# A change to a kernel

A Trainium2 kernel in raw Bass. Each change is traced through the code before it is run; then its result is given, and at the end why.

## The inputs

From the reference program:

~~~python
D_MODEL = 1024
BATCH = 1
SEQ = 512
DEPTH = 1
MLA_HEADS = 8
MLA_NOPE = 64
MLA_ROPE = 32
MLA_V = 64
MLA_Q_LORA = 512
MLA_KV_LORA = 256
DIL_HEADS = 8
DIL_HEAD_DIM = 64
DIL_PATTERNS = ((128, 1), (512, 4), (2048, 16))
DIL_WIDTH = DIL_HEADS * DIL_HEAD_DIM
MIX_WIDTH = MLA_HEADS * MLA_V + DIL_WIDTH
IN_COLS = MLA_Q_LORA + MLA_KV_LORA + MLA_ROPE + 3 * DIL_WIDTH
SPLITS = (MLA_Q_LORA,
          MLA_Q_LORA + MLA_KV_LORA,
          MLA_Q_LORA + MLA_KV_LORA + MLA_ROPE,
          MLA_Q_LORA + MLA_KV_LORA + MLA_ROPE + DIL_WIDTH,
          MLA_Q_LORA + MLA_KV_LORA + MLA_ROPE + 2 * DIL_WIDTH)
D_FF = 2816
CONV_WIDTH = 3
ROPE_THETA = 10000.0
EPS = 1e-6
Q_BLOCK = 128
NEG_INF = -1e30
N_META = 16
SSM_WIDTH = 1024
SSM_GROUP = 16
SSM_GROUPS = SSM_WIDTH // SSM_GROUP
SSM_STATE = 64
DT_MIN = 1e-3
DT_MAX = 1e-1
HGRN_WIDTH = 1024
HGRN_HEAD_DIM = 128
HGRN_HEADS = HGRN_WIDTH // HGRN_HEAD_DIM
HGRN_CHUNK = 16
_drawn_inputs = setup_inputs
def setup_inputs(seed=0):
    out = dict(first_inputs(seed))
    for name, value in second_inputs(seed + 1).items():
        if name != "x":
            out[name + "_2"] = value
    return out
def setup_inputs(seed=0):
    import zlib
    import numpy as np
    out = dict(_drawn_inputs(seed))
    spreads = {}
    factors = {'g_mix_norm': 8.0,
     'g_q_lat': 8.0,
     'g_kv_lat': 8.0,
     'g_mla_q_nope': 8.0,
     'g_mla_q_pe': 8.0,
     'g_mla_k_nope': 8.0,
     'g_mla_k_pe': 8.0,
     'g_dil_q': 8.0,
     'g_dil_k': 8.0,
     'g_ffn_norm': 2.914,
     'b_conv': 7.138,
     'mix_norm_g_2': 3.794,
     'ssm_lambda_re_2': 64.0,
     'ssm_lambda_im_2': 26.2,
     'ssm_log_dt_2': 27.784,
     'ssm_b_re_2': 36.216,
     'ssm_b_im_2': 36.768,
     'ssm_c_re_2': 37.024,
     'ssm_c_im_2': 36.824,
     'hgrn_norm_g_2': 26.353,
     'ffn_norm_g_2': 12.32,
     'conv_b_2': 25.539,
     'final_norm_g_2': 8.117}
    for name, (base, spread) in spreads.items():
        noise = np.random.default_rng([zlib.crc32(name.encode()), seed]).standard_normal(out[name].shape)
        drawn = base * np.exp(spread * noise) if base else spread * noise
        out[name] = __import__('jax').numpy.asarray(drawn.astype(out[name].dtype))
    for name, factor in factors.items():
        out[name] = (out[name] * factor).astype(out[name].dtype)
    return out
~~~

## The kernel

This version passes the check below. Parts that the changes do not touch are left out, as marked.

~~~python
from contextlib import ExitStack
import numpy as np
import concourse.bass as bass
from concourse import mybir
ALU = mybir.AluOpType
ACT = mybir.ActivationFunctionType
F32 = mybir.dt.float32
F32R = mybir.dt.float32r
I32 = mybir.dt.int32
P = 128
D = 1024
KD = D // P
META = 16
SEQ = 512
T1, T2 = SEQ, META + SEQ
# ... lines 16 to 20 left out
LC = 8
NC5 = T2 // LC
SG, SH, SP = 64, 16, 64
PAIRS = SG // 2
BP, NB5 = 4, 8
CK = 16
NCK = T2 // CK
NB32 = NCK // 2
NB64 = NCK // 4
HEADS = 8
HD = 64
RD = 32
QL, KVL = 512, 256
# ... lines 34 to 57 left out
def host_constants():
# ... lines 59 to 78 left out
    mla = [np.zeros((P, P))] * 3 + [tri]
# ... lines 80 to 82 left out
    chunk = ((p[:, None] // 16 == p[None] // 16) & (p[:, None] <= p[None])) * 1.0
# ... lines 84 to 88 left out
    return np.concatenate([ident, ones, misc, b64, b32, rot(64), rot(32)] + mla + dil + [chunk],
                          axis=1).astype(np.float32)
CONST = {n: i * P for i, n in enumerate(["ident", "ones", "misc", "b64", "b32", "r64", "r32", "mla", "_m1",
                                         "_m2", "_m3", "dil", "_d1", "_d2", "_d3", "chunk"])}
NCONST = len(CONST) * P
# ... lines 94 to 136 left out
def make_plan():
# ... lines 138 to 160 left out
    p.gemm("og", 8)
    p.gemm("gb", 8)
# ... lines 163 to 170 left out
SPILLED = ["q", "f", "ga", "og", "gb"]
FFN_ORDER = [("up", 0, 16), ("up", 1, 16), ("down", 0, 8), ("up", 2, 12), ("down", 1, 8), ("down", 2, 8)]
def emit(nc, A, out):
# ... lines 174 to 176 left out
    with ctx:
        def sem(name):
            return ctx.enter_context(nc.semaphore(name))
        base = -(-nc.sbuf_base // 64) * 64
        end = nc.sbuf_usable_end
        def at(name, shape, off, dt=F32):
            n = 4 * int(np.prod(shape[1:]))
            assert base + off + n <= end, (name, base + off + n - end)
            return nc.alloc_sbuf_tensor_at(name, shape, dt, offset=base + off)
# ... lines 186 to 202 left out
        ZUO = o
        zu = at("zu", [P, NZU, T2], o)
        o += 4 * NZU * T2
        SQO = o
# ... lines 207 to 216 left out
        qodd = at("qodd", [P, HEADS // 2, T1], ZREG)
        kodd = at("kodd", [P, HEADS // 2, T1], ZREG + 16384)
        o += 8 * KD * T2
        FREE = o
# ... lines 221 to 238 left out
        posi = at("posi", [P, T1], TAB + 12288, I32)
# ... lines 240 to 242 left out
        asum = {g: at(f"asum{g}", [P, D], b) for g, b in ((2, TAB + 8192), (3, ZUO + 8192), (4, TAB + 8192), (5, TAB + 12288))}
        rtp = at("rtp", [P, 2, T1], TAB + 8192 + 4096)
        ring = [[at(f"ring{n}{i}", [P, D], b + 4096 * i) for i in range(RING)] for n, b in enumerate((FREE + 16384, ZUO))]
# ... lines 246 to 251 left out
        row = 4 * T2
        U5 = at("U5", [P, SG, NC5], FREE)
        Y5 = at("Y5", [P, SG, NC5], FREE)
        S5 = at("S5", [P, PAIRS, 2, NC5 + 1], FREE + R8)
        MC = FREE + R8 + 4 * PAIRS * 2 * (NC5 + 1)
        uD = [at(f"uD{i}", [P, LC, NC5], MC + row * i) for i in range(4)]
        WC = [at(f"WC{i}", [P, BP, 2, (LC + 1) * SH], MC + 4608 * i) for i in range(2)]
        TT = [at("TT0", [P, 2 * BP, P], MC + 9216), at("TT1", [P, 2 * BP, P], SQO)]
        tw = at("tw", [P, BP, (LC + 1) * SH], MC + 13312)
        MD = FREE + 50688
        XE = [at(f"XE{i}", [P, BP, 2, P], MD + 4096 * i) for i in range(2)]
        tx = at("tx", [P, BP, P], MD + 8192)
        xt = at("xt", [P, BP, P], MD + 10240)
        WE = [at(f"WE{i}", [P, BP, 2, P], MD + 12288 + 4096 * i) for i in range(4)]
        K16 = [at(f"K{i}", [SH, 2 * BP, P], MD + 20480 + 4096 * i) for i in range(2)]
# ... lines 267 to 272 left out
        tv = at("tv", [P, BP, (LC + 1) * SH], MP + 10496)
# ... lines 274 to 276 left out
        dtmp = at("dtmp", [SH, 2 * BP, SH], MP + 15872)
        crow = at("crow", [P, 2, 4, P], ZUO)
        pta = at("pta", [P, 512], ZUO)
        ptb = at("ptb", [P, 512], ZUO + 2048)
        braw = at("braw", [P, 2, PAIRS, SH], ZUO + 4096)
        s5row = at("s5row", [PAIRS, 3, P], ZUO + 8192)
        drow = at("drow", [SG, SH], ZUO + 9728)
        dtrow = at("dtrow", [PAIRS, 2], ZUO + 9792)
        u_dram = nc.dram_tensor("u_scratch", (KD, P, LC, NC5), F32, kind="Internal").ap()
        y_dram = nc.dram_tensor("y_scratch", (KD, P, LC, NC5), F32, kind="Internal").ap()
# ... lines 287 to 293 stand in the diff
        QH = at("QH", [P, KD, T2], FREE + R8)
        yblo = at("yblo", [P, KD, T2], FREE + R8, F32R)
        KH = at("KH", [P, KD, T2], FREE + 2 * R8)
        ybhi = at("ybhi", [P, KD, T2], FREE + 2 * R8, F32R)
        Vt = at("Vt", [P, TB2, D], MD)
        yahi = at("yahi", [P, KD, T2], MD, F32R)
        ME = MD + 20480
        LF = at("LF", [P, KD, T2], ME)
        Sg = [at(f"Sg{i}", [P, NB64, P], ME + 8192 * i) for i in range(2)]
        mrg = at("mrg", [P, KD, T2], ME)
        ko = at("ko", [P, 4, P], ME + R8)
        sT = [at(f"sT{i}", [P, TB2, P], ME + R8 + 2048 + 2560 * i) for i in range(2)]
        ogt = [at(f"ogt{i}", [P, T2], ME + R8 + row * i) for i in range(4)]
        dec = at("dec", [P, KD, NCK], SQO)
        dec2 = at("dec2", [P, KD, NB32], SQO + 4 * KD * NCK)
        dpair = at("dpair", [P, KD, NB64, 2], SQO + 4 * KD * (NCK + NB32))
        dquad = at("dquad", [P, KD, NB64, 4], 4 * CONST["mla"] + row)
        kout = at("kout", [P, T2], RSO)
        gat = [at(f"gat{i}", [P, T2], ZUO + row * i) for i in range(2)]
        gtile = [at(f"gtile{i}", [P, T2], b) for i, b in enumerate((SQO, SQO + row, RSO))]
# ... lines 314 to 316 left out
        ps = ctx.enter_context(nc.psum_tensor("ps", [P, 8, 512], F32))
        def const(name, rows=P, n=P):
            return cst[0:rows, CONST[name]:CONST[name] + n]
        def col(name, k=0, rows=slice(0, P)):
# ... lines 321 to 330 left out
        def late_pair(ap):
            return ap.rearrange("p (c r t) -> p c r t", r=2, t=2 * CK)[:, :, 1, :]
        def second(ap):
            return ap.rearrange("p (c r t) -> p c r t", r=2, t=CK)[:, :, 1, :]
# ... lines 335 to 373 left out
        u5_in = bulk_in[6:8]
        ys_out = sem("ys_out")
        xe_done, xe_t, we_done, e_mm, e_done = sem("xe_done"), sem("xe_t"), sem("we_done"), sem("e_mm"), sem("e_done")
        scan_t, scan_u, scan_done, tt_zero = sem("scan_t"), sem("scan_u"), sem("scan_done"), sem("tt_zero")
        wc_done, k_mm, k_out, k_done, y_mm, y_done = (sem("wc_done"), sem("k_mm"), sem("k_out"), sem("k_done"),
                                                      sem("y_mm"), sem("y_done"))
        tt_in = [sem("tt_in0"), sem("tt_in1")]
        yT_in, gelu_done, yhi_done, ylo_done, ya_done = (sem("yT_in"), sem("gelu_done"), sem("yhi_done"),
                                                         sem("ylo_done"), sem("ya_done"))
# ... lines 383 to 389 stand in the diff
                                                         sem("o_mm"), sem("o_done"))
        osq_done, ostat_mm, oln_done, ors_done, on_done = (sem("osq_done"), sem("ostat_mm"), sem("oln_done"),
                                                           sem("ors_done"), sem("on_done"))
        og_done, ybhi_done, yblo_done, yahi_done, yalo_done = (
            sem("og_done"), sem("ybhi_done"), sem("yblo_done"), sem("yahi_done"), sem("yalo_done"))
        mrg_done, mrghi_done, mrglo_done = sem("mrg_done"), sem("mrghi_done"), sem("mrglo_done")
        fin_done, ot_mm, ot_done, s_out = sem("fin_done"), sem("ot_mm"), sem("ot_done"), sem("s_out")
        half_mm, res_half, acc_done, rmid_done = sem("half_mm"), sem("res_half"), sem("acc_done"), sem("rmid_done")
        gfin_in, act_fin = sem("gfin_in"), sem("act_fin")
# ... lines 399 to 447 left out
        def half(n, h):
            w = (T1 if n in (3, 6) else T3 if n == 5 else T2) // 2
            t0 = h * w + (SKIP if n == 5 else 0)
            return slice(t0, t0 + w)
        def job_half(n, h):
            return slice(0, HT2 - META) if n == 4 and h == 0 else slice(HT2 - META, T1) if n == 4 else half(n, h)
# ... lines 454 to 483 left out
        SCAN_STEPS = NC5 - 2
        TS2 = [0, P, 2 * P, 3 * P, T2 - P]
        STEPS = [(kind, hp, i) for kind in ("dil", "mla") for hp in range(HEADS // 2) for i in range(QB)]
# ... lines 487 to 491 left out
        SUM_STEPS = [t for t in range(HEADS // 2 * QB, NS) if t % QB >= 2]
# ... lines 493 to 513 left out
        def unit_views(name, j):
            def whole(src, k=KD, c=P):
                return [(lambda s: s[:, 0:k * c].rearrange("p (k c) -> p k c", k=k), src)]
            if name in ("ql", "kvl"):
                c0 = (0 if name == "ql" else QL) + j * P
                return whole(w_in[:, :, c0:c0 + P])
# ... lines 520 to 522 left out
            if name in ("dq", "dk"):
                c0 = QL + KVL + RD + (0 if name == "dq" else 512) + j * P
                return whole(w_in[:, :, c0:c0 + P])
            if name == "dv":
                c0 = QL + KVL + RD + 1024
                return whole(w_in[:, 2 * j:2 * j + 2, c0:c0 + 512], 2, 512)
# ... lines 529 to 593 left out
        def ffn_loads(eng, f):
            up, down = kpn(A[f["up"]][0]), kpn(A[f["down"]][0])
            for kind, c, n in FFN_ORDER:
                n0 = plan.w_load[U[f["key"] + kind + str(c)]]
                if f["g2"] is None and (kind, c) == ("down", 2):
                    eng.wait_ge(marks, plan.full[J[f["key"] + "up2"] + 11])
                    eng.dma_start(gfin[:, :], A["final_norm_g_2"].rearrange("(a d) -> a d", a=1).to_broadcast([P, D]))\
# ... lines 601 to 610 left out
        def _(sp):
# ... lines 612 to 614 left out
            def ada_block(u):
                r, half, kind = u // 4, u // 2 % 2, u % 2
                c0 = D * (1 - kind) + 256 * r
                if u >= 8:
                    sp.wait_ge(bulk_in[u % 8], 16)
                sp.dma_start(adab[:, u, :, :], w_ada[:, 4 * half:4 * half + 4, c0:c0 + 256]).then_inc(bulk_in[u % 8], 16)
# ... lines 621 to 648 left out
            rope = slice(HD, HD + RD)
# ... lines 650 to 652 left out
            for tiles in (HT[rope, 12:16, :], kodd[rope, :, :]):
                sp.dma_start(tiles, HT[0:RD, 18:19, :].to_broadcast([RD, 4, T1])).then_inc(rows_in, 16)
# ... lines 655 to 661 left out
            def cols(src, c0):
                return lambda i, j: src[:, :, bass.ds(i * 4 * P + (j * P + c0), P)]
            def plain(src, c0):
                return [(lambda s: s[:].rearrange("p (k c) -> p k c", k=KD), src[:, :, c0:c0 + P])]
            def weights(name, j):
                c0 = {"u": 0, "q": 1024, "f": 2048, "og": 4096, "ga": 5120, "gb": 6144}
# ... lines 668 to 670 left out
                if name in c0:
                    return plain(w_in2, c0[name] + j * P)
# ... lines 673 to 677 left out
            def u_gather(k):
# ... lines 679 to 682 left out
                for j in range(LC):
                    sp.dma_start(U5[SH * j:SH * j + SH, 8 * k:8 * k + 8, :], u_view[j]).then_inc(u5_in[k % 2], 16)
            def shifted(b):
# ... lines 686 to 689 left out
                for j in range(LC):
                    sp.dma_start(TT[b % 2][SH * j:SH * j + SH, :, SH * j:P], K16[b % 2][:, :, 0:P - SH * j])\
# ... lines 692 to 720 left out
            loads("og", 0, 2)
# ... lines 722 to 724 left out
            loads("og", 2, 8)
            for name in ("gb", "glu", "sp", "hp"):
# ... lines 727 to 737 left out
        def _(act):
# ... lines 739 to 1028 left out
            def u_job(j):
# ... lines 1030 to 1033 left out
                for b in range(2):
                    ins = act.activation(uD[j % 4][:, :, b * NC5 // 2:(b + 1) * NC5 // 2],
# ... lines 1036 to 1082 left out
            for b in range(NB5):
                act.wait_ge(y_mm, b + 1)
                act.activation(Y5[:, 8 * b:8 * b + 8, :].rearrange("p (q r) c -> p r q c", r=2),
                               ps[:, 4:6, 0:4 * NC5].rearrange("p r (q c) -> p r q c", c=NC5), ACT.Copy).then_inc(y_done, 1)
# ... lines 1087 to 1094 left out
            def gate_exps(h):
                act.wait_ge(cum_done, h + 1)
                if h >= 2:
                    act.wait_ge(dec_done, h - 1)
# ... lines 1099 to 1102 left out
            for j in range(TB2):
                ahead("i2", j)
                if j < 4:
                    gate_log(2 * j)
                    gate_log(2 * j + 1)
                value_job(2, j)
            for j in range(TB2):
                ahead("i3", j)
                gate_exps(j)
# ... lines 1112 to 1120 stand in the diff
                act.activation(QH[:, h, 0:256], ps[:, 4, 0:256], ACT.Copy)
                act.activation(QH[:, h, 256:T2], ps[:, 5, 0:272], ACT.Copy).then_inc(o_done, 1)
                act.wait_ge(o_done, h + 1)
# ... lines 1124 to 1135 stand in the diff
                    for k in (2 * h - 2, 2 * h - 1):
                        act.activation(y5[:, k, :], y5[:, k, :], ACT.Gelu_apprx_tanh).then_inc(gelu_done, 1)
            act.wait_ge(marks, plan.full[J["gb"] + 7])
            act.wait_ge(gelu_done, KD)
            for k in range(KD):
                act.activation(zhi[:, k, :], y5[:, k, :], ACT.Copy).then_inc(yhi_done, 1)
            heads_out(HEADS - 1)
            wait_spilled(act, "gb", 6)
            wait_spilled(act, "gb", 7)
# ... lines 1145 to 1147 left out
            act.wait_ge(o_mm, HEADS)
# ... lines 1149 to 1163 left out
            act.wait_ge(oln_done, HEADS)
            for j in range(8):
                ahead("sp", j)
                if j == 0:
                    for h in range(HEADS):
# ... lines 1169 to 1201 left out
        def _(pe):
# ... lines 1203 to 1228 left out
            pe.transpose(ps[:, 2, 0:KD], crows[:, :], const("ident", KD, KD)).then_inc(start_mm, 1)
            pe.wait_ge(s_xin, 16 * QB)
            for k in range(KD):
                if k >= 2:
                    pe.wait_ge(xt_done, k - 1)
                for t in range(QB):
                    mm = pe.transpose(ps[:, 5 + k % 2, t * P:(t + 1) * P], xrow[:, t, k * P:(k + 1) * P], const("ident"))
# ... lines 1236 to 1251 left out
            for b in range(NBLK):
                r = min(P, NROWS - b * P)
                mm = pe.transpose(ps[:, 1, b * P:b * P + r], prow[0:r, b, :], const("ident", r, r))
            mm.then_inc(start_mm, 1)
            pe.wait_ge(s_meta, 16)
            for k in range(KD):
                mm = pe.transpose(ps[:, 7, k * META:(k + 1) * META], metar[:, k * P:(k + 1) * P],
                                  const("ident", META, META))
# ... lines 1260 to 1280 left out
            def half_stats(n, h):
                def parts(q, i):
                    if n < 6:
                        return [(ps[:, 4 + q, 0:half(n, q).stop - half(n, q).start], const("ones"), square(n, i)[:, half(n, q)])]
                    return [(ps[:, 4 + q, t:t + 1], square(n, i)[:, (2 * q + t) * P:(2 * q + t + 1) * P], const("ones", n=1))
# ... lines 1286 to 1318 left out
            def block_sums(r):
# ... lines 1320 to 1322 left out
                for i in range(2):
                    for kind in range(2):
                        c = 4 * r + 2 * i + kind
                        mm = pe.matmul(ps[:, 4, c:c + 1], acol[r % 2][:, kind, i * P:(i + 1) * P],
                                       const("ones", n=1), start=True, stop=True)
# ... lines 1328 to 1360 left out
            def ada_sums(g):
# ... lines 1362 to 1366 left out
                for k in range(KD):
                    mm = pe.matmul(ps[:, 3 if g < 4 else 7, k:k + 1], asum[g][:, k * P:(k + 1) * P], const("ones", n=1), start=True, stop=True)
                mm.then_inc(mod_mm, 1)
            def lat_stats(n):
                for k in range(NORMS[n]["K"]):
                    pe.wait_ge(sq_done, sbase[n] + k + 1)
                    pe.matmul(ps[:, 3 + n, :], const("ones"), sqg[n - 1][:, k, :], start=k == 0,
# ... lines 1374 to 1389 left out
            def group_stats(g):
# ... lines 1391 to 1397 left out
                for m in range(len(s["tiles"])):
                    mm = pe.matmul(ps[:, 4 + m, :], const(s["ones"]), sqg[g % 2][:, m, :], start=True, stop=True)
                mm.then_inc(gstat_mm, 1)
            def group_rot(g, p):
# ... lines 1402 to 1409 left out
                for m in range(n):
                    mm = pe.matmul(ps[:, 1 + 2 * m, :], const("r%d" % GROUPS[g]["w"]), HT[:, t0 + m, :], start=True, stop=True)
# ... lines 1412 to 1459 left out
            def scores(q):
# ... lines 1461 to 1463 left out
                t, c = slice(i * P, (i + 1) * P), slice(0, (i + 1) * P)
                if q == NS // 2:
                    pe.wait_ge(rows_in, 128)
                for r in range(2):
                    if kind == "dil":
                        rows = slice(HD * r, HD * r + HD)
# ... lines 1470 to 1475 left out
            def turn(q):
                i = STEPS[q][2]
                for r in range(2):
# ... lines 1479 to 1481 left out
                    for j in range(i + 1):
                        mm = pe.transpose(ps[:, 4 + r, j * P:(j + 1) * P], pb[:, q % 4, r, j * P:(j + 1) * P],
                                          const("ident"))
                    mm.then_inc(at_t, 1)
            def values(q):
                kind, hp, i = STEPS[q]
                V = Vm if kind == "mla" else Vd
# ... lines 1489 to 1561 left out
            def turn_out(j):
# ... lines 1563 to 1565 left out
                for t in range(QB):
                    mm = pe.transpose(ps[:, 6 + j % 2, t * P:(t + 1) * P], xT[:, j, META + t * P:META + (t + 1) * P],
                                      const("ident"))
                mm.then_inc(ot_mm, 1)
            def turn_last(h):
# ... lines 1571 to 1575 left out
                for t in range(2):
                    mm = pe.transpose(ps[:, 7 - h, t * P:(t + 1) * P],
                                      xT[:, 7, META + (2 * h + t) * P:META + (2 * h + t + 1) * P], const("ident"))
                mm.then_inc(ot_mm, 1)
            def ssm_turn():
                pe.wait_ge(s5_in, 16 * 22)
                pe.wait_ge(dt_wide, 1)
                for c in range(3):
                    pe.transpose(ps[:, 6, c * PAIRS:(c + 1) * PAIRS], s5row[:, c, :], const("ident", PAIRS, PAIRS))
                pe.transpose(ps[0:SH, 6, 3 * PAIRS:3 * PAIRS + SG], drow[:, :], const("ident", SG, SG))
                for c in range(2):
                    for o in range(4):
                        mm = pe.transpose(ps[:, 7 - 3 * c, o * P:(o + 1) * P], crow[:, c, o, :], const("ident"))
                mm.then_inc(s5_turn, 1)
            def turn_xe(b):
# ... lines 1591 to 1596 left out
                for q in range(BP):
                    for c in range(2):
                        k = 2 * q + c
                        mm = pe.transpose(ps[:, 6 + k // 4, (k % 4) * P:(k % 4 + 1) * P], XE[b % 2][:, q, c, :],
                                          const("ident"))
                mm.then_inc(xe_t, 1)
            def chunk_ends(b):
# ... lines 1604 to 1607 left out
                for q in range(BP):
                    for c in range(2):
                        for r in range(2):
                            col0 = ((q % 2) * 2 + c) * NC5
                            mm = pe.matmul(ps[r * SP:(r + 1) * SP, 4 + q // 2, col0:col0 + NC5],
                                           WE[b % 4][:, q, c, r * SP:(r + 1) * SP], U5[:, 2 * (BP * b + q) + r, :],
# ... lines 1614 to 1629 left out
            def kernels(b):
# ... lines 1631 to 1636 left out
                for q in range(BP):
                    for c in range(2):
                        for g in range(2):
                            r = slice(SP * g, SP * g + SP)
                            mm = pe.matmul(ps[0:SH, 6 + g, q * P:(q + 1) * P], BB[r, c, BP * b + q, :],
                                           WC[b % 2][r, q, c, 0:P], start=c == 0, stop=c == 1)
                mm.then_inc(k_mm, 1)
            def outputs(b):
                pe.wait_ge(tt_in[b % 2], 16 * LC * (b // 2 + 1))
# ... lines 1646 to 1660 stand in the diff
                for j in range(TB2):
                    n = J[name] + j
                    wait_emptied(pe, n)
                    out = ps[:, 2 * (n % 2), 0:256]
                    for k in range(KD):
                        uu, o = (U[name] + k // 4) % NHL, (k % 4) * 256
                        if j == 0 and k % 4 == 0:
                            pe.wait_ge(split_done, U[name] + k // 4 + 1)
                        for a, x in ((whi, zhi), (wlo, zhi), (whi, zlo)):
# ... lines 1670 to 1686 left out
            def head_scores(h):
# ... lines 1688 to 1690 left out
                if h == 1:
                    pe.wait_ge(sT_done, 3)
                if h >= 2:
                    pe.wait_ge(o_done, h - 1)
                for b, t0 in enumerate(TS2):
                    w, q0 = (P, t0) if b < 4 else (CK, T2 - CK)
                    mm = pe.matmul(ps[:, 4 if b < 4 else 5, (b % 4) * P:(b % 4) * P + w], KH[:, h, t0:t0 + P],
                                   QH[:, h, q0:q0 + w], start=True, stop=True)
                mm.then_inc(gsc_mm, 1)
            def head_keys(h):
                pe.wait_ge(kout_done, 2 * h + 1)
                if h:
                    pe.wait_ge(st_done, NB64 * (h - 1) + 7)
                for b in range(4):
                    mm = pe.transpose(ps[:, 6, b * P:(b + 1) * P], kout4[:, b * P:(b + 1) * P], const("ident"))
                mm.then_inc(kt_mm, 1)
            def head_second(h):
                pe.wait_ge(sT_done, 3 * h + 1)
                pe.wait_ge(q32_done, 2 * h + 1)
                for b in range(4):
                    for m in range(2):
                        k0 = b * P + 64 * m
                        mm = pe.matmul(ps[64 * m:64 * m + 64, 5, 256 + 64 * b:320 + 64 * b].rearrange("p (k t) -> p k t", t=CK),
                                       KH[:, h, k0:k0 + 64], second(QH[:, h, b * P:(b + 1) * P]), start=True, stop=True)
                mm.then_inc(gsc_mm, 1)
            def head_third(h):
                pe.wait_ge(kout_done, 2 * h + 2)
                for b in range(4):
                    for m in range(2):
                        k0 = b * P + 64 * m
                        mm = pe.matmul(ps[64 * m:64 * m + 64, 4, 64 * b:64 * b + 64].rearrange("p (k t) -> p k t", t=2 * CK),
                                       kout[:, k0:k0 + 64], late_pair(QH[:, h, b * P:(b + 1) * P]), start=True, stop=True)
                mm.then_inc(gsc_mm, 1)
            def head_deltas(h):
                pe.wait_ge(ko_done, h + 1)
                if h:
                    pe.wait_ge(st_done, NB64 * h)
                else:
                    wait_job_out(pe, J["i3"] + TB2 - 2)
                    wait_job_out(pe, J["i3"] + TB2 - 1)
                for b in range(4):
                    for g in range(2):
                        r = slice(4 * CK * g, 4 * CK * g + 4 * CK)
                        mm = pe.matmul(ps[:, 6 + g, b * P:(b + 1) * P], ko[r, b, :], Vt[r, b, h * P:(h + 1) * P],
                                       start=True, stop=True)
                mm.then_inc(dl_mm, 1)
            def head_values(h):
                pe.wait_ge(sT_done, 3 * min(h + 2, HEADS))
                pe.wait_ge(q32_done, 2 * h + 2)
                pe.wait_ge(st_done, NB64 * (h + 1))
# ... lines 1741 to 1744 left out
                for b in range(TB2):
                    w, q0 = (P, TS2[b]) if b < 4 else (CK, T2 - CK)
                    pe.matmul(o_cols(q0, w), Vt[:, b, h * P:(h + 1) * P], sT[h % 2][:, b, 0:w], start=True, stop=False,
                              skip_group_check=True)
                    for c in range(max(q0 // (4 * CK), 1), -(-(q0 + w) // (4 * CK))):
                        n = min(4 * CK, T2 - 4 * CK * c)
                        mm = pe.matmul(o_cols(4 * CK * c, n), Sg[h % 2][:, c - 1, :], QH[:, h, 4 * CK * c:4 * CK * c + n],
                                       start=False, stop=True, skip_group_check=True)
                mm.then_inc(o_mm, 1)
            def gate_job(m):
                name, j = ("og", m) if m < 8 else ("gb", m - 8)
                gemm(name, j, zx(zhi), zx(zlo), T3)
# ... lines 1757 to 1773 stand in the diff
                if j % 2 == 0:
                    for h in (j, j + 1):
                        pe.wait_ge(osq_done, h + 1)
                        if h == 0:
                            pe.wait_ge(o_done, HEADS)
                        if h == 1:
                            pe.wait_ge(st_done, NB64 * HEADS)
                        if h >= 2:
                            pe.wait_ge(oln_done, h - 1)
                        for b, t0, t1 in halves(T2):
                            mm = pe.matmul(ps[:, 4 + 2 * (h % 2) + b, 0:HT2], const("ones"), KH[:, h, t0:t1],
# ... lines 1785 to 1795 left out
        def _(dve):
# ... lines 1797 to 1841 left out
            misc = cst[:, CONST["misc"]:CONST["misc"] + P]
# ... lines 1843 to 1889 left out
            for t in range(QB):
                ins = dve.tensor_scalar(diag[:, t, :], const("ident"), small[:, 56 + t:57 + t], None, ALU.mult)
# ... lines 1892 to 2045 left out
            def masked(q, r):
                kind, hp, i = STEPS[q]
                w = (i + 1) * P
                scale = (HD + RD if kind == "mla" else HD) ** -0.5
# ... lines 2050 to 2052 left out
                dve.tensor_tensor_reduce(pb[:, q % 4, r, 0:w], ps[:, 2 * (q % 2) + r, 0:w],
                                         cst[:, CONST[kind] + 512 - w:CONST[kind] + 512], -scale, 3e38, ALU.add,
# ... lines 2055 to 2106 left out
            def ffn(b):
# ... lines 2108 to 2110 left out
                for kind, c, n in FFN_ORDER:
# ... lines 2112 to 2137 left out
                    if b == 0 and (kind, c) == ("up", 2):
                        dve.wait_ge(s5_in, 16 * 22)
                        dve.tensor_copy(s5row[:, 2, :].rearrange("q (r p) -> q r p", r=2),
                                        dtrow[:, :].unsqueeze(2).to_broadcast([PAIRS, 2, SP])).then_inc(dt_wide, 1)
# ... lines 2142 to 2150 left out
            def rows_out(j):
                dve.wait_ge(ot_mm, j + 1)
                dve.tensor_tensor(orow[:, :, j * P:(j + 1) * P], ps[:, 6 + j % 2, :].rearrange("p (t d) -> p t d", d=P),
                                  gfin[:, j * P:(j + 1) * P].unsqueeze(1).to_broadcast([P, QB, P]), ALU.mult)\
# ... lines 2155 to 2188 left out
            def over_h(v):
                return v.unsqueeze(2).to_broadcast([P, PAIRS, SH])
# ... lines 2191 to 2200 left out
            def double(n):
                by = [Pw[:, c, n:n + 1, :].to_broadcast([P, n, PAIRS]) for c in range(2)]
# ... lines 2203 to 2275 left out
            def xe_real(b):
                q = slice(BP * b, BP * b + BP)
                if b >= 2:
                    dve.wait_ge(xe_t, b - 1)
                shape = [P, BP, LC, SH]
                o = XE[b % 2][:, :, 0, :].rearrange("p q (j h) -> p q j h", h=SH)
                t = xt[:, :, :].rearrange("p q (j h) -> p q j h", h=SH)
                pw = [Pr[:, c, :, q].rearrange("p j q -> p q j").unsqueeze(3).to_broadcast(shape) for c in range(2)]
                bb = [BB[:, c, q, :].unsqueeze(2).to_broadcast(shape) for c in range(2)]
# ... lines 2285 to 2290 left out
            link(dve.memset(S5[:, :, :, 0:1], 0.0))
            def ends_out(b):
                dve.wait_ge(e_mm, b + 1)
                dve.tensor_copy(S5[:, BP * b:BP * b + BP, :, 1:NC5 + 1].rearrange("p (b q) c t -> p b (q c) t", b=2),
                                ps[:, 4:6, 0:4 * NC5].rearrange("p b (k t) -> p b k t", k=4)).then_inc(e_done, 1)
            def wc_real(b):
                q = slice(BP * b, BP * b + BP)
# ... lines 2298 to 2302 left out
                shape = [P, BP, LC + 1, SH]
                o = WC[b % 2][:, :, 0, :].rearrange("p q (j h) -> p q j h", h=SH)
                t = tw[:, :, :].rearrange("p q (j h) -> p q j h", h=SH)
                pw = [Pw[:, c, :, q].rearrange("p j q -> p q j").unsqueeze(3).to_broadcast(shape) for c in range(2)]
                cc = [CC[:, c, q, :].unsqueeze(2).to_broadcast(shape) for c in range(2)]
# ... lines 2308 to 2311 left out
            def skip(b):
                shape = [SH, 2 * BP, SH]
                link(dve.tensor_tensor(dtmp[:, :, :], const("ident", SH, SH).unsqueeze(1).to_broadcast(shape),
                                       Dg[:, 8 * b:8 * b + 8].unsqueeze(2).to_broadcast(shape), ALU.mult))
# ... lines 2316 to 2319 left out
            def scan(j0, j1):
                for j in range(j0, min(j1, SCAN_STEPS)):
                    if j:
                        dve.wait_ge(scan_done, j)
                    dve.tensor_tensor(sc5[:, :, :, :], AA[:, :, :, :],
                                      S5[:, :, :, j + 1:j + 2].rearrange("p q c a -> p q (a c)").unsqueeze(2)
                                      .to_broadcast([P, PAIRS, 2, 2]), ALU.mult).then_inc(scan_t, 1)
                    dve.wait_ge(scan_t, j + 1)
                    nxt = S5[:, :, :, j + 2:j + 3].rearrange("p q c a -> p q (a c)")
# ... lines 2329 to 2366 left out
            def into_gates(h):
# ... lines 2368 to 2370 left out
                link(dve.tensor_copy(dec[:, h, :], ex[h % 2][:, :].rearrange("p (c t) -> p c t", t=CK)[:, :, CK - 1]))
                pairs = dec[:, h, 0:NCK - 1].rearrange("p (c r) -> p c r", r=2)
                dve.tensor_tensor(dec2[:, h, :], pairs[:, :, 0], pairs[:, :, 1], ALU.mult).then_inc(dec_done, 1)
                dve.wait_ge(em_done, h + 1)
                dve.wait_ge(cum_done, h + 1)
                dve.tensor_tensor(KH[:, h, :], KH[:, h, :], LF[:, h, :], ALU.mult).then_inc(kin_done, 1)
            dve.wait_ge(rmask_done, 1)
            for j in range(TB2):
                ahead("i2", j)
            for h in range(HEADS):
                dve.wait_ge(lf_done, h + 1)
                link(dve.tensor_tensor_scan(LF[:, h, :], rmask[:, :], LF[:, h, :], 0.0, ALU.mult, ALU.add))
                dve.tensor_scalar(KH[:, h, :], KH[:, h, :], gsc[:, 0, h:h + 1], gsc[:, 3, h:h + 1], ALU.mult, ALU.add)\
# ... lines 2384 to 2409 stand in the diff
                    else:
                        dve.wait_ge(st_done, n)
                        dve.scalar_tensor_tensor(out=Sg[h % 2][:, c, :], in0=Sg[h % 2][:, c - 1, :],
                                                 scalar=dquad[:, h, c, 0:1], in1=delta, op0=ALU.mult, op1=ALU.add)\
# ... lines 2414 to 2426 stand in the diff
                mask = cst[:, CONST["misc"] + 64:CONST["misc"] + P].bitcast(I32).rearrange("p (k t) -> p k t", t=CK)
                dve.copy_predicated(s[:, 0:4, :].rearrange("p b (k r t) -> p b k r t", r=2, t=CK)[:, :, :, 1, :],
                                    mask.unsqueeze(1).to_broadcast([P, 4, 4, CK]),
                                    ps[:, 5, 256:512].rearrange("p (b k t) -> p b k t", b=4, t=CK)).then_inc(sT_done, 1)
                dve.wait_ge(gsc_mm, 3 * h + 3)
                dve.wait_ge(sT_done, 3 * h + 2)
                c0 = CONST["misc"] + 6
                for k in range(2):
                    ins = dve.copy_predicated(
                        s[:, 0:4, :].rearrange("p b (k r t) -> p b k r t", r=2, t=2 * CK)[:, :, k, 1, :],
# ... lines 2437 to 2445 stand in the diff
            dve.wait_ge(ylo_done, KD)
            def ya_low(j):
                dve.wait_ge(yahi_done, j + 1)
                dve.tensor_tensor(yalo[:, j, :], y5[:, j, :], yahi[:, j, :].bitcast(F32), ALU.subtract).then_inc(yalo_done, 1)
            for j in range(8):
                ahead("glu", j)
                wait_job_out(dve, J["glu"] + j)
                dve.tensor_tensor(y5[:, j, :], y5[:, j, :], gat[j % 2][:, :], ALU.mult).then_inc(ya_done, 1)
# ... lines 2454 to 2458 left out
            for j in range(8):
# ... lines 2460 to 2477 left out
                dve.tensor_tensor(by_chunk(mrg[:, j, :]), acc(n, T2).rearrange("p b (j c) -> p b j c", c=NC5),
# ... lines 2479 to 2506 left out
            for h in range(2):
                dve.wait_ge(ot_mm, KD + h)
                r = slice(7 * P, 8 * P)
                dve.tensor_tensor(orow[:, 2 * h:2 * h + 2, r], ps[:, 7 - h, 0:2 * P].rearrange("p (t d) -> p t d", d=P),
                                  gfin[:, r].unsqueeze(1).to_broadcast([P, 2, P]), ALU.mult).then_inc(ot_done, 1)
# ... lines 2512 to 2518 left out
        def _(pool):
            pool.dma_start(posi[:, :], A["positions"][0:1, :].to_broadcast([P, SEQ])).then_inc(s_pos, 16)
# ... lines 2521 to 2527 left out
            def cosines(g, p):
# ... lines 2529 to 2531 left out
                pool.tensor_tensor(HT[:, t0:t0 + n, :], HT[:, t0:t0 + n, :],
                                   tab[:, w:w + 1, :].to_broadcast([P, n, T1]), ALU.mult).then_inc(gcos_done, 1)
# ... lines 2534 to 2568 left out
            for c, n in enumerate(("ssm_c_re_2", "ssm_c_im_2")):
                v = A[n][0].rearrange("(o q r) h p -> o r q h p", q=8, r=2)
                for o in range(4):
                    for r in range(2):
                        pool.wait_ge(marks, plan.full[next(up_jobs)])
                        pool.dma_start(crow[:, c, o, r * SP:(r + 1) * SP], v[o, r]).then_inc(s5_in, 16)
# ... lines 2575 to 2577 left out
            plink(pool.memset(rmask[:, :].rearrange("p (c t) -> p c t", t=CK)[:, :, 0], 0.0))
            pool.wait_ge(s5_bb, 1)
            for b in range(NB5):
                q = slice(BP * b, BP * b + BP)
# ... lines 2582 to 2585 left out
                shape = [P, BP, LC, SH]
                o = XE[b % 2][:, :, 1, :].rearrange("p q (j h) -> p q j h", h=SH)
                t = tx[:, :, :].rearrange("p q (j h) -> p q j h", h=SH)
                pw = [Pr[:, c, :, q].rearrange("p j q -> p q j").unsqueeze(3).to_broadcast(shape) for c in range(2)]
                bb = [BB[:, c, q, :].unsqueeze(2).to_broadcast(shape) for c in range(2)]
# ... lines 2591 to 2598 left out
            for k in range(2):
                ins = pool.memset(TT[k][:, :, :], 0.0)
            ins.then_inc(tt_zero, 1)
            for b in range(NB5):
                q = slice(BP * b, BP * b + BP)
                if b >= 2:
                    pool.wait_ge(y_mm, b - 1)
                shape = [P, BP, LC + 1, SH]
                o = WC[b % 2][:, :, 1, :].rearrange("p q (j h) -> p q j h", h=SH)
                t = tv[:, :, :].rearrange("p q (j h) -> p q j h", h=SH)
                pw = [Pw[:, c, :, q].rearrange("p j q -> p q j").unsqueeze(3).to_broadcast(shape) for c in range(2)]
                cc = [CC[:, c, q, :].unsqueeze(2).to_broadcast(shape) for c in range(2)]
# ... lines 2611 to 2614 left out
            pool.wait_ge(y_mm, NB5)
            for name, tiles, done in (("f", KH, hgate_in), ("q", QH, qgate_in)):
                for k in range(4):
                    wait_spilled(pool, name, 2 * k)
                    wait_spilled(pool, name, 2 * k + 1)
                    pool.dma_start(tiles[:, 2 * k:2 * k + 2, :], z_dram[name][2 * k:2 * k + 2].rearrange("k p t -> p k t"))\
                        .then_inc(done[k], 16)
            for k in range(2):
                pool.memset(sT[k][:, :, :], 0.0)
# ... lines 2624 to 2630 stand in the diff
                else:
                    pool.wait_ge(rmask_done, 1)
                chunks = KH[:, h, 0:T1].rearrange("p (q c t) -> p q c t", c=4, t=CK)
                pool.tensor_tensor(kout4[:, :].rearrange("p (q c t) -> p q c t", c=4, t=CK), chunks,
                                   dquad[:, h, :, :].unsqueeze(3).to_broadcast([P, NB64, 4, CK]), ALU.mult)\
                    .then_inc(kout_done, 1)
                pool.tensor_tensor(kout[:, 0:T1].rearrange("p (q c t) -> p q c t", c=4, t=CK)[:, :, 0:2, :], chunks[:, :, 0:2, :],
                                   dpair[:, h, :, :].unsqueeze(3).to_broadcast([P, NB64, 2, CK]), ALU.mult)\
                    .then_inc(kout_done, 1)
            def query_second(h):
                pool.wait_ge(gsc_mm, 3 * h + 1)
                q2 = second(QH[:, h, 0:(NCK - 1) * CK])
                pairs = dec[:, h, 0:NCK - 1].rearrange("p (c r) -> p c r", r=2)
                pool.tensor_tensor(q2, q2, pairs[:, :, 0].unsqueeze(2).to_broadcast([P, NB32, CK]), ALU.mult)\
                    .then_inc(q32_done, 1)
            def query_third(h):
                pool.wait_ge(gsc_mm, 3 * h + 3)
                q3 = late_pair(QH[:, h, 0:T1])
                pairs = dec2[:, h, :].rearrange("p (c r) -> p c r", r=2)
                pool.tensor_tensor(q3, q3, pairs[:, :, 0].unsqueeze(2).to_broadcast([P, NB64, 2 * CK]), ALU.mult)\
                    .then_inc(q32_done, 1)
            keys_out(0)
            for h in range(HEADS):
                query_second(h)
                query_third(h)
                if h + 1 < HEADS:
                    keys_out(h + 1)
            def og_load(h):
                wait_spilled(pool, "og", h)
                if h >= 4:
                    pool.wait_ge(og_done, h - 3)
                pool.dma_start(ogt[h % 4][:, :], z_dram["og"][h]).then_inc(hgate_in[h % 4], 16)
            def gate_load(m):
                name, j = ("ga", m) if m < 8 else ("gb", m - 8)
# ... lines 2665 to 2670 left out
            pool.wait_ge(o_mm, HEADS)
# ... lines 2672 to 2698 left out
~~~

## The check

Each version is built for the chip and then run in the instruction-level simulator with its race detector on. The run must end, and the outputs must be finite and agree with the reference within bounds. A version can fail by a data race, a semaphore race, a deadlock, NaN or inf, wrong values, a read of memory that it has not written, or a refusal by the build. The simulator fills memory that was never written with NaN and refuses most reads of bytes that still belong to an earlier tile.

## Change 1, to the kernel above

~~~diff
--- before.py
+++ after.py
@@ -287,7 +287,7 @@
         z_dram = {n: nc.dram_tensor(n + "_scratch", (KD, P, T2), F32, kind="Internal").ap() for n in SPILLED}
         spill = [at(f"spill{i}", [P, T2], ZUO + row * i) for i in range(2)]
         ex = [at("ex0", [P, T2], ZUO + 2 * row), at("ex1", [P, T2], SQO + row)]
-        kout4 = at("kout4", [P, T1], ZUO + 2 * row)
+        kout4 = at("kout4", [P, T1], 4 * CONST["mla"])
         rmask = at("rmask", [P, T2], 4 * CONST["mla"])
         y5 = at("y5", [P, KD, T2], FREE)
         yalo = at("yalo", [P, KD, T2], FREE, F32R)
@@ -383,7 +383,7 @@
         lb_in, lb_sig, lb_done = sem("lb_in"), sem("lb_sig"), sem("lb_done")
         lf_done, cum_done, ep_done, em_done, kin_done, dec_done = (
             sem("lf_done"), sem("cum_done"), sem("ep_done"), sem("em_done"), sem("kin_done"), sem("dec_done"))
-        q32_done = sem("q32_done")
+        q32_done, decay_done = sem("q32_done"), sem("decay_done")
         rmask_done, xe_re, wc_re = sem("rmask_done"), sem("xe_re"), sem("wc_re")
         kout_done, kt_mm, ko_done = sem("kout_done"), sem("kt_mm"), sem("ko_done")
         gsc_mm, sT_done, dl_mm, st_done, o_mm, o_done = (sem("gsc_mm"), sem("sT_done"), sem("dl_mm"), sem("st_done"),
@@ -1112,9 +1112,11 @@
                 value_job(3, j)
             for h in range(TB2, HEADS):
                 gate_exps(h)
-            def gate_job(m):
+            def gate_ahead(m):
                 name, j = ("og", m) if m < 8 else ("gb", m - 8)
                 ahead(name, j)
+            def gate_out(m):
+                name, j = ("og", m) if m < 8 else ("gb", m - 8)
                 spilled(name, j, ACT.Silu if m < 8 else ACT.Sigmoid)
             def heads_out(h):
                 act.wait_ge(o_mm, h + 1)
@@ -1124,12 +1126,14 @@
                 act.activation(KH[:, h, :], QH[:, h, :], ACT.Square).then_inc(osq_done, 1)
             act.wait_ge(yT_in, 16 * KD)
             for h in range(HEADS):
+                gate_ahead(2 * h)
                 act.wait_ge(kt_mm, h + 1)
                 if h:
                     act.wait_ge(dl_mm, h)
                 act.activation(ko[:, :, :].rearrange("p b d -> p (b d)"), ps[:, 6, :], ACT.Copy).then_inc(ko_done, 1)
-                gate_job(2 * h)
-                gate_job(2 * h + 1)
+                gate_out(2 * h)
+                gate_ahead(2 * h + 1)
+                gate_out(2 * h + 1)
                 if h:
                     heads_out(h - 1)
                 if 1 <= h <= 4:
@@ -1646,15 +1650,20 @@
                 pe.wait_ge(scan_done, SCAN_STEPS)
                 if b:
                     pe.wait_ge(y_done, b)
+                def rows_of(m, g, q):
+                    return ps[64 * m:64 * m + 64, 4 + g, q * NC5:(q + 1) * NC5]
                 for q in range(BP):
-                    o = [ps[:, 4 + g, q * NC5:(q + 1) * NC5] for g in range(2)]
                     for g in range(2):
-                        pe.matmul(o[g], TT[b % 2][:, 2 * q + g, :], U5[:, 8 * b + 2 * q + g, :], start=True, stop=False)
+                        for m in range(2):
+                            pe.matmul(rows_of(m, g, q), TT[b % 2][:, 2 * q + g, 64 * m:64 * m + 64],
+                                      U5[:, 8 * b + 2 * q + g, :], start=q == 0, stop=False, skip_group_check=True)
+                for q in range(BP):
                     for c in range(2):
-                        for g in range(2):
-                            r = slice(SP * g, SP * g + SP)
-                            mm = pe.matmul(o[g], WC[b % 2][r, q, c, SH:], S5[r, BP * b + q, c, 0:NC5],
-                                           start=False, stop=c == 1)
+                        for m in range(2):
+                            for g in range(2):
+                                r = slice(SP * g, SP * g + SP)
+                                mm = pe.matmul(rows_of(m, g, q), WC[b % 2][r, q, c, SH + 64 * m:SH + 64 * m + 64],
+                                               S5[r, BP * b + q, c, 0:NC5], start=False, stop=c == 1, skip_group_check=True)
                 mm.then_inc(y_mm, 1)
             def value_jobs(c):
                 name = "i%d" % c
@@ -1757,17 +1766,17 @@
             pe.wait_ge(rmask_done, 1)
             for h in range(HEADS):
                 head_scores(h)
-                if h:
-                    head_keys(h)
                 gate_job(2 * h)
-                if h == 0:
-                    head_keys(h)
+                head_keys(h)
                 head_second(h)
                 head_third(h)
-                head_deltas(h)
+                if h == HEADS - 1:
+                    head_deltas(h)
                 gate_job(2 * h + 1)
                 if h:
                     head_values(h - 1)
+                if h < HEADS - 1:
+                    head_deltas(h)
             head_values(HEADS - 1)
             for j in range(8):
                 gemm("glu", j, zx(zhi), zx(zlo), T2, fresh=(ylo_done, 0) if j == 0 else None)
@@ -2384,26 +2393,41 @@
                    .then_inc(cum_done, 1)
             for j in range(TB2):
                 ahead("i3", j)
+            def decays(h0, h1):
+                dve.wait_ge(dec_done, h1)
+                h = slice(h0, h1)
+                d = dec[:, h, 0:NCK - 1].rearrange("p h (q c) -> p h q c", c=4)
+                d2 = dec2[:, h, :].rearrange("p h (q r) -> p h q r", r=2)
+                link(dve.tensor_copy(dquad[:, h, :, 2], d2[:, :, :, 1]))
+                dve.tensor_copy(dquad[:, h, :, 3], d[:, :, :, 3])
+                dve.tensor_copy(dpair[:, h, :, 0], d2[:, :, :, 0])
+                dve.tensor_copy(dpair[:, h, :, 1], d[:, :, :, 1])
+                dve.tensor_tensor(dquad[:, h, :, 0], d2[:, :, :, 0], d2[:, :, :, 1], ALU.mult)
+                dve.tensor_tensor(dquad[:, h, :, 1], d[:, :, :, 1], dquad[:, h, :, 2], ALU.mult).then_inc(decay_done, 1)
+            def own_scores(h):
+                s = sT[h % 2]
+                dve.wait_ge(gsc_mm, 3 * h + 1)
+                if h >= 2:
+                    dve.wait_ge(o_mm, h - 1)
+                mask = const("chunk")
+                dve.copy_predicated(s[:, 4, 0:CK], mask[:, P - CK:P].bitcast(I32), ps[:, 5, 0:CK])
+                dve.copy_predicated(s[:, 0:4, :], mask.bitcast(I32).unsqueeze(1).to_broadcast([P, 4, P]),
+                                    ps[:, 4, :].rearrange("p (b t) -> p b t", b=4)).then_inc(sT_done, 1)
             for h in range(HEADS):
                 into_gates(h)
+                if h == 0:
+                    decays(0, 1)
+                if h == 6:
+                    own_scores(0)
             dve.wait_ge(kin_done, HEADS)
-            dve.wait_ge(dec_done, HEADS)
-            d = dec[:, :, 0:NCK - 1].rearrange("p h (q c) -> p h q c", c=4)
-            d2 = dec2[:, :, :].rearrange("p h (q r) -> p h q r", r=2)
-            link(dve.tensor_copy(dquad[:, :, :, 2], d2[:, :, :, 1]))
-            dve.tensor_copy(dquad[:, :, :, 3], d[:, :, :, 3])
-            dve.tensor_copy(dpair[:, :, :, 0], d2[:, :, :, 0])
-            dve.tensor_copy(dpair[:, :, :, 1], d[:, :, :, 1])
-            dve.tensor_tensor(dquad[:, :, :, 0], d2[:, :, :, 0], d2[:, :, :, 1], ALU.mult)
-            dve.tensor_tensor(dquad[:, :, :, 1], d[:, :, :, 1], dquad[:, :, :, 2], ALU.mult).then_inc(dec_done, 1)
+            decays(1, HEADS)
             def gate_job(m):
                 name, j = ("og", m) if m < 8 else ("gb", m - 8)
                 ahead(name, j)
-            def states(h, c0, c1):
-                for c in range(c0, c1):
+            def states(h):
+                dve.wait_ge(dl_mm, h + 1)
+                for c in range(NB64):
                     n = NB64 * h + c
-                    if c % 2 == 0:
-                        dve.wait_ge(dl_mm, h + 1)
                     delta = ps[:, 6 + c % 2, (c // 2) * P:(c // 2 + 1) * P]
                     if c == 0:
                         dve.tensor_copy(Sg[h % 2][:, c, :], delta).then_inc(st_done, 1)
@@ -2414,13 +2438,8 @@
                            .then_inc(st_done, 1)
             for h in range(HEADS):
                 s = sT[h % 2]
-                dve.wait_ge(gsc_mm, 3 * h + 1)
-                if h >= 2:
-                    dve.wait_ge(o_mm, h - 1)
-                mask = const("chunk")
-                dve.copy_predicated(s[:, 4, 0:CK], mask[:, P - CK:P].bitcast(I32), ps[:, 5, 0:CK])
-                dve.copy_predicated(s[:, 0:4, :], mask.bitcast(I32).unsqueeze(1).to_broadcast([P, 4, P]),
-                                    ps[:, 4, :].rearrange("p (b t) -> p b t", b=4)).then_inc(sT_done, 1)
+                if h:
+                    own_scores(h)
                 gate_job(2 * h)
                 dve.wait_ge(gsc_mm, 3 * h + 2)
                 dve.wait_ge(sT_done, 3 * h + 1)
@@ -2437,9 +2456,11 @@
                         cst[:, c0 + k:c0 + k + 1].bitcast(I32).unsqueeze(1).to_broadcast([P, 4, 2 * CK]),
                         ps[:, 4, 0:256].rearrange("p (b k t) -> p b k t", b=4, t=2 * CK)[:, :, k, :])
                 ins.then_inc(sT_done, 1)
-                states(h, 0, 4)
+                if h == HEADS - 1:
+                    states(h)
                 gate_job(2 * h + 1)
-                states(h, 4, 8)
+                if h < HEADS - 1:
+                    states(h)
             for k in range(KD):
                 dve.wait_ge(yhi_done, k + 1)
                 dve.tensor_tensor(zlo[:, k, :], y5[:, k, :], zhi[:, k, :].bitcast(F32), ALU.subtract).then_inc(ylo_done, 1)
@@ -2624,7 +2645,7 @@
             pool.memset(kout[:, 0:T1], 0.0).then_inc(rmask_done, 1)
             def keys_out(h):
                 pool.wait_ge(kin_done, h + 1)
-                pool.wait_ge(dec_done, HEADS + 1)
+                pool.wait_ge(decay_done, 2 if h else 1)
                 if h:
                     pool.wait_ge(kt_mm, h)
                     pool.wait_ge(gsc_mm, 3 * h)
~~~

### Trace

1. Hunks in order.
- `kout4` [P,512] moves from `ZUO + 2*row` to `4*CONST["mla"]`.
- Semaphore `decay_done` is new.
- ACT: `gate_job` is split into `gate_ahead` and `gate_out`, and `gate_ahead(2*h)` now precedes the `kt_mm` wait.
- PE `outputs`: M=128 matmuls become two M=64 halves in banks 4/5, with `start=q == 0` and all TT products first.
- PE head loop: `head_keys` follows `gate_job(2*h)`. `head_deltas` runs last for h<7 and before `gate_job(15)` for h=7.
- DVE: `decays(0,1)` runs after `into_gates(0)`, `own_scores(0)` after `into_gates(6)`, and `decays(1,8)` after the loop. `states` is whole and follows `gate_job(2h+1)` for h<7.
- Pool: `keys_out` waits `decay_done` 1, then 2.

2. `kout4` bytes. "mla" is entry 7, so the offset is 7*512 = 3584 and `kout4` covers 3584..5632. `rmask` covers 3584..5696, and `dquad` covers 5696..6720 (8*8*4*4 = 1024). "chunk" begins at 15*512 = 7680. So `kout4` shares bytes with `rmask` and the mla mask only. Could the Pool overwrite `rmask` while the scans read it? All eight linked `tensor_tensor_scan` calls precede `into_gates(0)` on DVE, and `keys_out(0)` waits `kin_done` 1 and `decay_done` 1, both raised later on DVE. The mla mask is read in attention, long before the Pool's own rmask fill. The move is also necessary: `ex[0]` occupies `ZUO + 2*row` and is live while `keys_out(0)` may now run.

3. `decays`. `decays(0,1)` waits `dec_done` 1, raised by `into_gates(0)` after its linked `dec` copy and the `dec2` product. `dquad[...,1]` reads `dquad[...,2]`, whose copy is inside `link`. Slices: `dec[:, 0:1, 0:32]` becomes [P,1,8,4], and `dec2[:, 0:1, :]` becomes [P,1,8,2]; the shapes match. `dec` 1056 + `dec2` 512 + `dpair` 512 = 2080 bytes, below `ex1` at SQO+2112. The Pool's `query_second(0)` reads `dec[:,0]` under `decay_done` 1. Heads 1..7 come after `keys_out(h)`, which waits 2, and 2 follows `dec_done` 8. The ninth `dec_done` increment is gone. Its printed consumer, `HEADS + 1` in `keys_out`, is replaced, and ACT needs only `h - 1` ≤ 6.

4. `own_scores(0)` in the middle of the gate loop: can it deadlock? It waits `gsc_mm` 1, so PE must reach `head_scores(0)`. The i3 value jobs come first; DVE ran every `ahead("i3", j)` before this loop. ACT interleaves `gate_exps(j)`, j≤4, needing `dec_done` up to 3, met by `into_gates(2)`. The rest of `gate_exps` needs no PE. The opening waits of `head_scores` (lines 1688-1690) are left out; a per-head wait would be met, and nothing printed demands head 7. The Pool memsets of `sT` precede `rmask_done`, which DVE already waited for. `sT_done` becomes 1 here, and `own_scores(1)` gives 4, so the 3h+1 numbering holds.

5. `outputs`, b=0. `rows_of(m,g,q)` is partitions 64m..64m+63, bank 4+g, columns 66q..66q+65; 4*66 = 264 fits in 512. Does `start=False` for q=1..3 add old data? The q=0 matmul of each (m,g) clears the bits of its bank over the two quadrants it writes, so q=1..3 find clear bits and overwrite, as the Trainium skill's PSUM page states (a matmul without `first_mm` overwrites where the bit is clear). WC products come after every TT product and add. m=1's start touches quadrants 2,3 only, leaving m=0's bits. WC columns `SH+64m` end at 144 = (LC+1)*SH, in range.

6. Row tiles in `outputs`. WC for g=0 uses SBUF rows 0..63 into bank 4; g=1 uses rows 64..127 into bank 5. Two different 64-row tiles never target one bank. Output starts 0 and 64 are legal column tiles. `y_mm` rides the last matmul, and matmuls complete in program order; `y_done` guards the next block.

7. PE/ACT cycle, h=0. PE: scores, job 0, keys, second, third, job 1, deltas. ACT: `gate_ahead(0)`, wait `kt_mm` 1, copy ko, `gate_out(0)`, and so on. PE job 0 does not need ko. At h=3, job 6 reuses the banks of job 4, freed by ACT's `gate_out(4)` after `kt_mm` 3 and `dl_mm` 2, both issued earlier by PE. Job 7 reuses those of job 5, emptied in the same ACT trip. At h=7, ACT needs `dl_mm` 7, given by `head_deltas(6)` at the end of trip 6. The body of `ahead` is left out. Its new position on ACT is only earlier relative to `kt_mm`, and PE's job 2h likewise no longer stands behind `head_keys`.

8. Banks 6/7. `head_keys(h)` waits `st_done` 8(h-1)+7, meaning c=0..6 of head h-1, so the last bank-6 read (c=6) is finished; c=7 reads bank 7. ACT's ko read ends before `ko_done` admits `head_deltas(h)`, which also waits `st_done` 8h. ACT overwrites ko only after `dl_mm` h. No same-bank pair is left unordered.

9. Banks 4/5. `head_third` overwrites bank 4 after `head_second` has waited `sT_done` 3h+1. `head_values(h-1)` waits `sT_done` 3(h+1), so the third copy of head h is finished. `head_scores(h)` waits `o_done` h-1 for h≥2, and `sT_done` 3 at h=1.

10. `states`. Trip h<7: DVE runs `ahead(2h+1)` after `gsc_mm` 3h+3, then waits `dl_mm` h+1. PE issues job 2h+1, `head_values(h-1)` (needs `st_done` 8h, from the previous DVE trip), then `head_deltas(h)`: no cycle. For h=7 both sides put deltas/states before job 15, and `head_values(6)` needs 56 and `sT_done` 24, both reached. `Sg[h%2]` reuse: `own_scores(h)` waits `o_mm` h-1, covering head h-2; it still precedes `states(h)`. `Sg` lies on `LF` (ME..ME+16896), and `states(0)` follows DVE's `kin_done` HEADS wait.

11. Pool reuse. `keys_out(h+1)` waits `kt_mm` h+1 for `kout4` and `gsc_mm` 3h+3 for `kout`. Neither depends on `head_deltas`, so delaying the deltas leaves the Pool free. `keys_out(0)` still waits `rmask_done` for the kout memset before writing it.

12. Weighing: no printed line yields a fault. The riskiest new accesses are `kout4` over `rmask`, closed by `pool.wait_ge(kin_done, h + 1)` behind all scans, and the early `own_scores(0)`, which could hang only through unprinted waits in `head_scores`. The forecast is that the version should pass.

Verdict before the run: it passes the check (chance of passing: 83 in 100).

### Result

The version passed the check. It also gave the right result on a Trainium2 chip.

## Why change 1 passed

A near version failed with a data race:

~~~text
RaceCondition: Single-core race (core 0)
WRITE(kout4_157) without proper synchronization with prior op WRITE(ex0_155) which is Activation instruction #643, but this WRITE is only synchronized with Activation instructions through #638.
Prior Instruction I-2693 : ACT Activation wait:S[dec_done]>=1 out=[dt.float32@ex0_155_set:[[528, 128], [1, 528]]] in=[dt.float32@LF_167_set+1056:[[4224, 128], [1, 528]], 0, 1, 0] func=ActivationFunctionType.Exp  update:S[ep_done]++1
[cut]
~~~

From that version to this one:

~~~diff
--- before.py
+++ after.py
@@ -288,5 +288,5 @@
         spill = [at(f"spill{i}", [P, T2], ZUO + row * i) for i in range(2)]
         ex = [at("ex0", [P, T2], ZUO + 2 * row), at("ex1", [P, T2], SQO + row)]
-        kout4 = at("kout4", [P, T1], ZUO + 2 * row)
+        kout4 = at("kout4", [P, T1], 4 * CONST["mla"])
         rmask = at("rmask", [P, T2], 4 * CONST["mla"])
         y5 = at("y5", [P, KD, T2], FREE)
~~~

The change lets Pool start `keys_out(0)` early. Before it, `pool.wait_ge(dec_done, HEADS + 1)` held every `kout4` write until all eight `into_gates` were done, so `kout4` could share `ZUO + 2 * row` with `ex0`. Now `pool.wait_ge(decay_done, 2 if h else 1)` asks only for head 0.

The near version kept the shared address. Its message names the unordered pair: the write of `kout4` and I-2693, the Exp into `ex0`. That Exp's input offset of 1056 elements is 2*528, so it is head 2, and it waits only for `dec_done` >= 1. The same event opens `decays(0, 1)`, so nothing orders head 2's Exp with Pool's write.

The one differing line, `kout4 = at("kout4", [P, T1], 4 * CONST["mla"])`, puts `kout4` on bytes 3584 to 5632, inside `rmask` (3584 to 5696) and below `dquad` (5696). The printed readers of `rmask` there are the scans. Each is wrapped in `link`, all stand before `into_gates(0)` on DVE, and Pool's `pool.wait_ge(kin_done, h + 1)` waits for an increment raised after them. The rule is from the code and the message: two tiles may share bytes that different engines access only if a wait or an explicit drain orders the one engine's last access to those bytes through one before the other engine's first write to them through the other.

The trace in hindsight. The forecast was right. Step 2 decided it: it saw that `ex[0]` is live while `keys_out(0)` may run, and closed the new overlap with `rmask`. Step 11 is false in "Neither depends on `head_deltas`": for h >= 1, `kt_mm` h+1 comes from `head_keys(h)`, which waits `st_done` 8(h-1)+7, raised by `states(h-1)` after `dl_mm` h, hence after `head_deltas(h-1)`. Only `head_deltas(h)` is not needed. Steps 4 and 7 rested on left-out lines: the first waits of `head_scores`, parts of `gate_exps` and `into_gates`, and the body of `ahead`. The result settles that no hang arises there, and that the checker accepts the 64-column halves in `outputs`.

To carry over. When a wait for all heads is narrowed to a wait for the first head, list each tile written behind it and check its bytes against tiles that later heads still write, here `kout4` against `ex0`.
